# A change to a kernel

A Trainium2 kernel in raw Bass. Each change is traced through the code before it is run; then its result is given, and at the end why.

## The inputs

From the reference program:

~~~python
D_MODEL = 1024
BATCH = 1
SEQ = 256
DEPTH = 1
CHUNK = 64
N_META = 16
BLOCK = math.gcd(N_META, CHUNK)
N_MIXERS = 2
N_LAYERS_A = (DEPTH + N_MIXERS - 1) // N_MIXERS
N_LAYERS_B = DEPTH // N_MIXERS
EPS = 1e-6
D_FF = 2816
A_HEADS = 8
A_DK = D_MODEL // 2 // A_HEADS
A_DV = D_MODEL // A_HEADS
A_CONV = 4
A_QK = A_HEADS * A_DK
A_V = A_HEADS * A_DV
A_COLS = 2 * A_QK + 2 * A_V + 2 * A_HEADS
B_HEADS = 8
B_DK = 128
B_DV = D_MODEL // B_HEADS
B_F = B_HEADS * B_DK
B_I = B_HEADS * B_DV
B_COLS = 2 * B_F + 2 * B_I
DEPTH_2 = 2
HEAD_DIM = 64
N_ATT_HEADS = 8
ATT_WIDTH = N_ATT_HEADS * HEAD_DIM
N_CONV_GROUPS = 8
CONV_WIDTH = 512
MIX_WIDTH = ATT_WIDTH + CONV_WIDTH
IN_COLS = 4 * ATT_WIDTH + 4 * CONV_WIDTH
CONV_K = 3
DILATED_CONFIGS = ((128, 1), (512, 4), (2048, 16))
NUM_BUCKETS = 32
MAX_DISTANCE = 1024
Q_BLOCK = 128
_drawn_inputs = setup_inputs
def setup_inputs(seed=0):
    out = dict(first_inputs(seed))
    for name, value in second_inputs(seed + 1).items():
        if name != "x":
            out[name + "_2"] = value
    return out
def setup_inputs(seed=0):
    import zlib
    import numpy as np
    out = dict(_drawn_inputs(seed))
    spreads = {}
    factors = {'a_conv_b': 3.932, 'rel_bias_2': 3.425, 'post_norm_g_2': 4.11}
    for name, (base, spread) in spreads.items():
        noise = np.random.default_rng([zlib.crc32(name.encode()), seed]).standard_normal(out[name].shape)
        drawn = base * np.exp(spread * noise) if base else spread * noise
        out[name] = __import__('jax').numpy.asarray(drawn.astype(out[name].dtype))
    for name, factor in factors.items():
        out[name] = (out[name] * factor).astype(out[name].dtype)
    return out
~~~

## The kernel

This version passes the check below. Parts that the changes do not touch are left out, as marked.

~~~python
from contextlib import ExitStack
from functools import partial
import numpy as np
import concourse.bass as bass
from concourse import mybir
F32 = mybir.dt.float32
F32R = mybir.dt.float32r
ALU = mybir.AluOpType
ACT = mybir.ActivationFunctionType
AX_X = mybir.AxisListType.X
P = 128
D = 1024
KT = D // P
S = 256
NMETA = 16
T = S + NMETA
DFF = 2816
NF = DFF // P
NH = 8
EPS = 1e-6
NEG = -1.0e30
CH = 1024
NB_FFN = 2 * NF + NF
NB_A = 25 + 8
NB_L = 40
NCHUNK = 2 * NB_FFN + NB_A + 2 * NB_L
NADA = 48
V_NG = 0
V_CW = V_NG + 48
V_CB = V_CW + 32
V_BADA = V_CB + 8
V_PRE = V_BADA + 48
V_POST = V_PRE + 16
V_CW2 = V_POST + 16
V_C = V_CW2 + 24
V_GB = V_C + 8
NVEC = V_GB + 2
C_ID = 0
C_ONE = C_ID + 128
C_MASK = C_ONE + 128
C_EH = C_MASK + 272
C_SEL = C_EH + 64
NCONST = C_SEL + 1024
def bucket_of(rel):
    n = np.abs(rel)
    nf = np.maximum(n, 1).astype(np.float32)
    large = 8 + (np.log(nf / np.float32(8)) / np.float32(np.log(1024 / 8)) * np.float32(8)).astype(np.int32)
    large = np.minimum(large, 15)
    return np.where(rel > 0, 16, 0) + np.where(n < 8, n, large)
def shape_constants():
    c = np.zeros((P, NCONST), np.float32)
    c[:, C_ID:C_ID + 128] = np.eye(128)
    c[:, C_ONE:C_ONE + 128] = 1.0
    p = np.arange(P)[:, None]
    c[:, C_MASK:C_MASK + 272] = np.where(p <= np.arange(272)[None, :], 0.0, NEG)
    for h in range(NH):
        c[:, C_EH + 8 * h + h] = 1.0
        c[h, C_SEL + 128 * h:C_SEL + 128 * (h + 1)] = 1.0
    tab = np.zeros((32, 1024), np.float32)
    rel = np.arange(-255, 256)
    b = bucket_of(rel)
    tab[b, np.arange(511)] = 1.0
    mult = (np.abs(rel) <= 64).astype(np.float64) + (rel % 4 == 0) + (rel % 16 == 0)
    lm = np.where(mult > 0, np.log(np.maximum(mult, 1.0)), NEG)
    tab[0:8, 512:1023] = lm[None, :].astype(np.float32)
    return c, tab
class Eng:
    def __init__(self, sem):
        self.sem, self.n, self.ops, self.seen = sem, 0, [], {}
    def wait(self, *marks):
        for m in marks:
            if m is not None and self.seen.get(id(m[0]), 0) < m[1]:
                self.seen[id(m[0])] = m[1]
                self.ops.append((None, m))
    def __call__(self, fn, *after):
        self.wait(*after)
        self.n += 1
        self.ops.append((fn, (self.sem, 1)))
        return (self.sem, self.n)
    def quiet(self, fn, *after):
        self.wait(*after)
        self.ops.append((fn, None))
    def dma(self, fn, mark, *after):
        self.wait(*after)
        self.ops.append((fn, (mark[0], 16)))
        return mark
    def replay(self, eng):
        for fn, m in self.ops:
            if fn is None:
                eng.wait_ge(m[0], m[1])
            elif m is None:
                fn()
            else:
                fn().then_inc(m[0], m[1])
def build(nc, xT, wst, wada, vec, cst, tab, rb, outT):
    ctx = ExitStack()
    with ctx:
        def sb(name, shape, dt=F32, c=ctx):
            return c.enter_context(nc.sbuf_tensor(name, shape, dt))
        def sem(name):
            return ctx.enter_context(nc.semaphore(name))
        NRAW, NW, NADR = 5, 5, 3
        raw = sb("raw", [P, NRAW, CH])
        w1 = sb("w1", [P, NW, CH], F32R)
        w2 = sb("w2", [P, NW, CH], F32R)
        hT = sb("hT", [P, KT, T])
        u1 = sb("u1", [P, KT, T], F32R)
        u2 = sb("u2", [P, KT, T], F32R)
        yg = sb("yg", [P, KT, T])
        sq = sb("sq", [P, 4, T])
        sqa = sb("sqa", [P, T])
        tmp = sb("tmp", [P, 4, T])
        vc = sb("vc", [P, NVEC])
        cs = sb("cs", [P, NCONST])
        gh = sb("gh", [P, 24])
        cact = sb("cact", [P, KT])
        mod = sb("mod", [P, 48])
        G2 = sb("G2", [P, 2, KT])
        GP2 = sb("GP2", [P, 2, KT])
        sst = sb("sst", [P, 4])
        rst = sb("rst", [P, 4])
        eps3 = sb("eps3", [P, 4])
        diag = sb("diag", [P, T])
        Bt = sb("Bt", [P, NH, 384])
        ps = ctx.enter_context(nc.psum_tensor("ps", [P, 8, 512], F32))
        se = {k: sem("s_" + k) for k in ("pe", "act", "dve", "pool")}
        pe, act, dve, pool = (Eng(se[k]) for k in ("pe", "act", "dve", "pool"))
        sp = Eng(None)
        s_raw = [sem(f"s_raw{i}") for i in range(NRAW)]
        s_ada = [sem(f"s_ada{i}") for i in range(NADR)]
        s_in = [sem(f"s_in{i}") for i in range(6)]
        s_x = [sem(f"s_x{i}") for i in range(4)]
        s_out, s_msk = sem("s_out"), sem("s_msk")
        ident = cs[:, C_ID:C_ID + 128]
        ones = cs[:, C_ONE:C_ONE + 128]
        drt = nc.dram_tensor("bias_rows", [NH, 129 * 513], F32)
        m_vec = sp.dma(partial(nc.sync.dma_start, vc[:, :], vec), (s_in[2], 16))
        m_x = []
        for q in range(4):
            m_x += 2 * [sp.dma(partial(nc.sync.dma_start, hT[:, 2 * q:2 * q + 2, :], xT[:, 2 * q:2 * q + 2, :]),
                               (s_x[q], 16))]
        m_cst = sp.dma(partial(nc.sync.dma_start, cs[:, 0:C_MASK], cst[:, 0:C_MASK]), (s_in[0], 16))
        st = {"load": 0, "split": 0, "use": 0}
        used, split, freed = {}, {}, {}
        landed = {}
        def load():
            c = st["load"]
            st["load"] += 1
            m = (s_raw[c % NRAW], 16 * (c // NRAW + 1))
            landed[c] = sp.dma(partial(nc.sync.dma_start, raw[:, c % NRAW, :], wst[c]), m, freed.get(c - NRAW))
        def advance(upto):
            while st["split"] <= min(upto, NCHUNK - 1):
                c = st["split"]
                st["split"] += 1
                while st["load"] < min(c + NRAW, NCHUNK):
                    load()
                r, a, b = raw[:, c % NRAW, :], w1[:, c % NW, :], w2[:, c % NW, :]
                m = act(partial(nc.scalar.copy, a, r), landed[c], used.get(c - NW))
                split[c] = freed[c] = dve(partial(nc.vector.tensor_tensor, b, r, a.bitcast(F32), ALU.subtract),
                                          m, landed[c], used.get(c - NW))
        def chunk(ahead=True):
            c = st["use"]
            st["use"] += 1
            if ahead:
                advance(c + NW - 1)
            pe.wait(split[c])
            return c
        def done_chunk(c, mark):
            used[c] = mark
        free = {b: None for b in range(8)}
        rot = [0]
        def take():
            b = rot[0] % 4
            rot[0] += 1
            return b
        def tile_products(out, c, kt, x1, x2, first, last, mark):
            o = (kt % 8) * P
            a, b = w1[:, c % NW, o:o + P], w2[:, c % NW, o:o + P]
            pe.quiet(partial(nc.tensor.matmul, out, a, x1, start=first, stop=False))
            pe.quiet(partial(nc.tensor.matmul, out, a, x2, start=False, stop=False))
            f = partial(nc.tensor.matmul, out, b, x1, start=False, stop=last)
            return pe(f) if mark else pe.quiet(f)
        HB = 3
        ready = []
        def head(x1, x2, n, high, low, order=range(KT), hook=None, nb=HB):
            c_ = [chunk(i == 0) for i in range(nb)]
            b_ = [take() for _ in range(nb)]
            pe.wait(*[free[b] for b in b_])
            if high is um1:
                warm(5)
            for i, kt in enumerate(order):
                if hook:
                    hook(i)
                o = kt * P
                pe.wait(high[kt])
                for b, c in zip(b_, c_):
                    for w in (w1, w2):
                        pe.quiet(partial(nc.tensor.matmul, ps[:, b, 0:n], w[:, c % NW, o:o + P], x1[:, kt, :],
                                         start=i == 0 and w is w1, stop=False))
                pe.wait(low[kt])
                for b, c in zip(b_, c_):
                    f = partial(nc.tensor.matmul, ps[:, b, 0:n], w1[:, c % NW, o:o + P], x2[:, kt, :], start=False,
                                stop=i == KT - 1)
                    if i < KT - 1:
                        pe.quiet(f)
                    else:
                        m = pe(f)
                        done_chunk(c, m)
                        ready.append((b, m))
        def block(x1, x2, n, mid=None):
            if ready:
                return ready.pop(0)
            b = take()
            c = chunk()
            pe.wait(free[b])
            for kt in range(KT):
                if mid and kt == KT - 2:
                    mid()
                m = tile_products(ps[:, b, 0:n], c, kt, x1[:, kt, :], x2[:, kt, :], kt == 0, kt == KT - 1,
                                  kt == KT - 1)
            done_chunk(c, m)
            return b, m
        def row_of_tiles(n_out, n_k, x1, x2, n, evac, after):
            t = 0
            c = None
            if n_k == KT:
                head(x1, x2, n, *after)
                for j in range(n_out):
                    evac(j, *block(x1, x2, n, partial(early_sums, n) if j == n_out - 1 else None))
                return
            for j in range(n_out):
                b = take()
                pe.wait(free[b])
                for kt in range(n_k):
                    if j == n_out - 1 and kt == n_k // 2:
                        early_sums(n)
                    pe.wait(after[kt] if j == 0 else None)
                    if t % 8 == 0:
                        c = chunk()
                    end = t % 8 == 7 or kt == n_k - 1
                    m = tile_products(ps[:, b, 0:n], c, t, x1[:, kt, :], x2[:, kt, :], kt == 0, kt == n_k - 1, end)
                    if t % 8 == 7:
                        done_chunk(c, m)
                    t += 1
                evac(j, b, m)
        ad = {"load": 0, "use": 0}
        sb_acc, sb_adr = {}, []
        ada_used, ada_land, acc_m = {}, {}, {}
        def ada_load():
            k = ad["load"]
            ad["load"] += 1
            adr = sb_adr[k // 24]
            ada_land[k] = sp.dma(partial(nc.sync.dma_start, adr[:, k % NADR, :], wada[k]),
                                 (s_ada[k % NADR], 16 * (k // NADR + 1)), ada_used.get(k - NADR))
        def ada_step(acc, guard=None):
            k = ad["use"]
            ad["use"] += 1
            kt, third = (k % 24) // 3, k % 3
            a, w, c = acc[:, 1024 * third:1024 * third + 1024], sb_adr[k // 24][:, k % NADR, :], cact[:, kt:kt + 1]
            if kt == 0:
                m = dve(partial(nc.vector.tensor_scalar, a, w, c, None, ALU.mult), ada_land[k], m_cact, guard)
            else:
                m = dve(partial(nc.vector.scalar_tensor_tensor, a, w, c, a, ALU.mult, ALU.add), ada_land[k],
                        acc_m[third])
            ada_used[k] = acc_m[third] = m
            if ad["load"] % 24:
                ada_load()
        def ada_sums(l, acc):
            b = 5
            for n in range(24):
                ad_q.append((l, n, b, partial(nc.tensor.matmul, ps[:, b, n:n + 1], acc[:, 128 * n:128 * n + 128],
                                              ones[:, 0:1], start=True, stop=True)))
        def warm(count):
            pe.wait(free[4], m_cst)
            for _ in range(count):
                pe.quiet(partial(nc.tensor.matmul, ps[:, 4, 0:128], ones, ones, start=True, stop=True))
        def fill(count):
            for _ in range(min(count, len(ad_q))):
                l, n, b, f = ad_q.pop(0)
                if n == 0:
                    pe.wait(free[b], *acc_m.values())
                if n < 23:
                    pe.quiet(f)
                else:
                    ad["done"] = (l, b, pe(f))
        def ada_bias():
            if "done" in ad:
                l, b, m = ad.pop("done")
                free[b] = mod_m[l] = dve(partial(nc.vector.tensor_tensor, mod[:, 24 * l:24 * l + 24], ps[:, b, 0:24],
                                                 vc[:, V_BADA + 24 * l:V_BADA + 24 * l + 24], ALU.add), m, m_vec)
        ad_q = []
        mod_m = {}
        sqr = [None] * 4
        state = {"rms": None, "sqi": 0}
        def tok_tiles(n):
            return [(0, 128), (128, 256)] + ([(256, 272)] if n == T else [])
        def column_sums(src, n, first, last, *after):
            pe.wait(*after, free[7] if first else None)
            tt = tok_tiles(n)
            for j, (a, e) in enumerate(tt):
                f = partial(nc.tensor.matmul, ps[0:e - a, 7, j:j + 1], src[:, a:e], ones[:, 0:1],
                            start=(first and j == 0), stop=last, skip_group_check=True)
                m = pe(f) if j == len(tt) - 1 else pe.quiet(f)
            state["sum"] = m
            return m
        def square_beside(src, n, k, after):
            i = state["sqi"] % 4
            state["sqi"] += 1
            if k == 0:
                state["sqa"] = act(partial(nc.scalar.activation, sqa[:, 0:n], src, ACT.Square), after,
                                   state.get("sqa_read"))
                return
            q = act(partial(nc.scalar.activation, sq[:, i, 0:n], src, ACT.Square), after, sqr[i])
            if k < KT - 1:
                sqr[i] = state["sqa"] = pool(partial(nc.gpsimd.tensor_tensor, sqa[:, 0:n], sqa[:, 0:n],
                                                     sq[:, i, 0:n], ALU.add), q, state["sqa"])
            else:
                if ad_q:
                    fill(1)
                else:
                    warm(2)
                sqr[i] = column_sums(sq[:, i, :], n, False, True, q)
        def early_sums(n):
            state["sqa_read"] = column_sums(sqa, n, True, False, state["sqa"])
        def rms_broadcast(n):
            tt = tok_tiles(n)
            nt = len(tt)
            m = dve(partial(nc.vector.tensor_scalar, sst[:, 0:2], ps[:, 7, 0:2], 1.0 / D, EPS, ALU.mult, ALU.add),
                    state["sum"], state.get("pow"))
            if nt == 3:
                m = dve(partial(nc.vector.tensor_scalar, sst[0:16, 2:3], ps[0:16, 7, 2:3], 1.0 / D, EPS, ALU.mult,
                                ALU.add))
            free[7] = m
            m = state["pow"] = pool(partial(nc.gpsimd.tensor_tensor, rst[:, 0:nt], sst[:, 0:nt], eps3[:, 0:nt],
                                            ALU.pow), m, m_eps, state.get("diag"))
            if ad_q:
                fill(3)
            else:
                warm(5)
            for j, (a, e) in enumerate(tt):
                q = dve(partial(nc.vector.tensor_scalar, diag[0:e - a, a:e], cs[0:e - a, C_ID:C_ID + e - a],
                                rst[0:e - a, j:j + 1], None, ALU.mult), m, state.get("bc"))
                mm = pe(partial(nc.tensor.matmul, ps[:, 6, a:e], cs[0:e - a, C_ONE:C_ONE + 128],
                                diag[0:e - a, a:e], start=True, stop=True), q, free[6])
            ada_bias()
            state["diag"] = q
            state["bc"] = mm
            return mm
        tmpr = [None] * 4
        ustate = {"use": None}
        um, um1 = {}, {}
        def normalise(n, off, gain, shift, r_mark, h_marks, extra=None):
            out = []
            for k in range(KT):
                i = k % 4
                m = dve(partial(nc.vector.scalar_tensor_tensor,
                    tmp[:, i, 0:n], hT[:, k, off:off + n], gain(k), ps[:, 6, 0:n], ALU.mult, ALU.mult),
                    r_mark, h_marks[k], tmpr[i], extra)
                last = m
                if shift is None:
                    a = act(partial(nc.scalar.copy, u1[:, k, 0:n], tmp[:, i, 0:n]), m, ustate["use"])
                    out.append((k, i, a, None))
                else:
                    a = act(partial(nc.scalar.activation, u1[:, k, 0:n], tmp[:, i, 0:n], ACT.Identity,
                                                                  bias=shift(k)), m, ustate["use"])
                    out.append((k, i, a, shift(k)))
                um1[k] = a
                if k >= 1:
                    low(out, n)
            free[6] = last
            low(out, n)
            return None
        def low(out, n):
            k, i, a, s = out.pop(0)
            if s is None:
                m = dve(partial(nc.vector.tensor_tensor, u2[:, k, 0:n], tmp[:, i, 0:n],
                                                        u1[:, k, 0:n].bitcast(F32), ALU.subtract), a)
            else:
                m = dve(partial(nc.vector.scalar_tensor_tensor, u2[:, k, 0:n], tmp[:, i, 0:n], s,
                                                               u1[:, k, 0:n].bitcast(F32), ALU.add,
                                                               ALU.subtract), a)
            tmpr[i] = m
            um[k] = m
        def sums_of(n, off, h_marks):
            q, sl = {}, {}
            for k in range(KT):
                if k:
                    i = sl[k] = state["sqi"] % 4
                    state["sqi"] += 1
                    q[k] = act(partial(nc.scalar.activation, sq[:, i, 0:n], hT[:, k, off:off + n], ACT.Square),
                               h_marks[k], sqr[i])
                    if k < 5:
                        sqr[i] = acc = pool(partial(nc.gpsimd.tensor_tensor, sqa[:, 0:n], sqa[:, 0:n],
                                                    sq[:, i, 0:n], ALU.add), q[k], acc)
                else:
                    acc = act(partial(nc.scalar.activation, sqa[:, 0:n], hT[:, 0, off:off + n], ACT.Square),
                              h_marks[0], state.get("sqa_read"))
            a, b, c = sl[5], sl[6], sl[7]
            m = dve(partial(nc.vector.tensor_tensor, sq[:, b, 0:n], sq[:, a, 0:n], sq[:, b, 0:n], ALU.add), q[5],
                    q[6])
            m = sqr[a] = sqr[b] = dve(partial(nc.vector.tensor_tensor, sq[:, c, 0:n], sq[:, b, 0:n], sq[:, c, 0:n],
                                              ALU.add), q[7], m)
            state["sqa_read"] = column_sums(sqa, n, True, False, acc)
            sqr[c] = column_sums(sq[:, c, :], n, False, True, m)
            return rms_broadcast(n)
        for _ in range(3):
            load()
        m_eps = pool(partial(nc.gpsimd.memset, eps3[:, :], -0.5))
        m_sst = pool(partial(nc.gpsimd.memset, sst[:, :], 1.0))
        dve.wait(m_sst)
        m_th = act(partial(nc.scalar.activation, tmp[:, 0, 0:8], vc[:, V_C:V_C + 8], ACT.Tanh, scale=0.5), m_vec)
        m_t = dve(partial(nc.vector.scalar_tensor_tensor, tmp[:, 1, 0:8], tmp[:, 0, 0:8], 1.0, vc[:, V_C:V_C + 8],
                                                         ALU.add, ALU.mult), m_th, m_vec)
        m_cact = dve(partial(nc.vector.tensor_scalar, cact[:, :], tmp[:, 1, 0:8], 0.5, None, ALU.mult), m_t)
        for i, g in enumerate((1, 5)):
            m_gh = dve(partial(nc.vector.tensor_scalar, gh[:, 8 * i:8 * i + 8],
                                                                vc[:, V_NG + 8 * g:V_NG + 8 * g + 8],
                                                                0.5, None, ALU.mult))
        tmpr[0] = tmpr[1] = m_cact
        pe.wait(m_cst)
        rbs = sb("rbs", [32, 8])
        ygf = yg[:, :, :].rearrange("p k t -> p (k t)")
        tb, brow = ygf[0:32, 0:1024], ygf[0:8, 1088:1600]
        m_sel = sp.dma(partial(nc.sync.dma_start, cs[0:8, C_SEL:NCONST], cst[0:8, C_SEL:NCONST]), (s_in[1], 16))
        m_msk = sp.dma(partial(nc.sync.dma_start, cs[:, C_MASK:C_EH + 64], cst[:, C_MASK:C_EH + 64]),
                       (s_msk, 16))
        m_tb = sp.dma(partial(nc.sync.dma_start, tb, tab), (s_in[3], 16))
        m_rb = sp.dma(partial(nc.sync.dma_start, rbs[:, :], rb), (s_in[4], 16))
        def bias_rows():
            b = take()
            m = pe(partial(nc.tensor.matmul, ps[0:8, b, 0:512], rbs[:, :], tb[:, 0:512], start=True, stop=True),
                   m_tb, m_rb, free[b])
            m = free[b] = dve(partial(nc.vector.tensor_tensor, brow, ps[0:8, b, 0:512], tb[0:8, 512:1024],
                                                              ALU.add), m)
            dst = bass.AP(tensor=drt, offset=0, ap=[[129 * 513, NH], [513, P], [1, 512]])
            rows_ = brow.unsqueeze(1).broadcast_to([8, P, 512])
            w = sp.dma(partial(nc.sync.dma_start, dst, rows_), (s_in[5], 16), m)
            src = bass.AP(tensor=drt, offset=127, ap=[[512, P], [129 * 513, NH], [1, 384]])
            return w, sp.dma(partial(nc.sync.dma_start, Bt[:, :, :], src), (s_in[5], 32), w)
        br_m = {}
        def ffn(n, gh_of, guard, hm, off):
            fx = ExitStack()
            h1 = sb(f"h1_{n}", [P, NF, n], F32R, fx)
            h2 = sb(f"h2_{n}", [P, NF, n], F32R, fx)
            sb_acc[n] = sb(f"acc_{n}", [P, 3072], F32, fx)
            sb_adr.append(sb(f"adr_{n}", [P, NADR, CH], F32, fx))
            hf = sb(f"hf_{n}", [P, 2, n], F32, fx)
            si = sb(f"si_{n}", [P, 2, n], F32, fx)
            fx.close()
            x1, x2 = u1[:, :, 0:n], u2[:, :, 0:n]
            pend = []
            hfr = [None, None]
            hmk = {}
            acc = sb_acc[n]
            act.wait(guard)
            dve.wait(guard)
            sp.wait(guard)
            for _ in range(NADR):
                ada_load()
            def finish():
                j, m = pend.pop(0)
                i = j % 2
                a = act(partial(nc.scalar.copy, h1[:, j, :], hf[:, i, :]), m)
                hmk[j] = hfr[i] = dve(partial(nc.vector.tensor_tensor, h2[:, j, :], hf[:, i, :],
                                                                 h1[:, j, :].bitcast(F32), ALU.subtract), a)
            head(x1, x2, n, um1, um, nb=2 if n == T else HB)
            for j in range(NF):
                i = j % 2
                if j:
                    ada_step(acc)
                if j == 8 and n == T:
                    br_m.update(zip("rw", bias_rows()))
                bg, mg = block(x1, x2, n)
                s = free[bg] = act(partial(nc.scalar.activation, si[:, i, :], ps[:, bg, 0:n], ACT.Silu), mg, hfr[i])
                bu, mu = block(x1, x2, n)
                m = free[bu] = dve(partial(nc.vector.tensor_tensor, hf[:, i, :], si[:, i, :], ps[:, bu, 0:n],
                                                                   ALU.mult), s, mu, hfr[i])
                pend.append((j, m))
                if len(pend) > 1:
                    finish()
            ustate["use"] = mu
            finish()
            act.wait(br_m["r"])
            def evac(j, b, mk):
                square_beside(ps[:, b, 0:n], n, j, mk)
                if j < 3:
                    ada_step(acc)
                if j == 5:
                    ada_sums(0 if n == T else 1, acc)
                    fill(5)
                free[b] = ygm[j] = act(partial(nc.scalar.mul, yg[:, j, 0:n], ps[:, b, 0:n], gh_of(j)), mk, m_gh)
            ygm = {}
            row_of_tiles(KT, NF, h1, h2, n, evac, hmk)
            return add_back(n, off, ygm, hm)
        def add_back(n, off, ygm, hm, sums=False, last=False):
            r = rms_broadcast(n)
            fill(12)
            res, mul = {}, {}
            def add(k):
                eng, e = (pool, nc.gpsimd) if (sums or last) and k in (1, 3, 5) else (dve, nc.vector)
                res[k] = eng(partial(e.tensor_tensor, hT[:, k, off:off + n], hT[:, k, off:off + n],
                                     yg[:, k, 0:n], ALU.add), mul[k], hm[k])
                if sums:
                    i = state["sqi"] % 4
                    state["sqi"] += 1
                    q = act(partial(nc.scalar.activation, sq[:, i, 0:n], hT[:, k, off:off + n], ACT.Square),
                            res[k], sqr[i])
                    if k == 0:
                        warm(6)
                    sqr[i] = column_sums(sq[:, i, :], n, k == 0, k == KT - 1, q)
            for k in range(KT):
                mul[k] = dve(partial(nc.vector.tensor_tensor, yg[:, k, 0:n], yg[:, k, 0:n], ps[:, 6, 0:n],
                                     ALU.mult), r, ygm[k])
                if k:
                    add(k - 1)
            free[6] = mul[KT - 1]
            add(KT - 1)
            return [res[k] for k in range(KT)]
        def vg(i):
            return lambda k: vc[:, V_NG + 8 * i + k:V_NG + 8 * i + k + 1]
        hm = m_x
        r = sums_of(T, 0, hm)
        advance(1)
        dve.wait(m_vec)
        normalise(T, 0, vg(0), None, r, hm)
        hm = ffn(T, lambda j: gh[:, j:j + 1], None, hm, 0)
        r = sums_of(T, 0, hm)
        normalise(T, 0, vg(2), None, r, hm)
        ax = ExitStack()
        zp = sb("zp", [P, 2, T + 3], F32, ax)
        cv = sb("cv", [P, 2, T], F32, ax)
        qk = sb("qk", [P, 8, T], F32, ax)
        vT = sb("vT", [P, 2, T], F32, ax)
        Vs = sb("Vs", [P, 3, NH, P], F32, ax)
        Wt = sb("Wt", [P, 2, 416], F32, ax)
        SW = sb("SW", [P, 2, 416], F32, ax)
        og = sb("og", [P, NH, S], F32, ax)
        y1 = sb("y1", [P, NH, S], F32R, ax)
        y2 = sb("y2", [P, NH, S], F32R, ax)
        g8 = sb("g8", [8, 6, T], F32, ax)
        rows = sb("rows", [8, 5, S], F32, ax)
        acol = sb("acol", [P, 3, 8], F32, ax)
        ax.close()
        numT = yg
        m_ffn = (pe.sem, pe.n)
        pe_done = m_ffn
        act.wait(pe_done)
        dve.wait(pe_done)
        x1, x2 = u1[:, :, :], u2[:, :, :]
        mz = dve(partial(nc.vector.memset, zp[:, :, 0:3], 0.0))
        act.wait((dve.sem, dve.n))
        head(x1, x2, T, um1, um)
        b, m = block(x1, x2, T)
        gi, fx_, t1, t2, Fc, on = (g8[:, i, :] for i in range(6))
        m_gi = dve(partial(nc.vector.tensor_scalar, gi, ps[0:8, b, 0:T], vc[0:8, V_GB:V_GB + 1], None, ALU.add), m)
        m_f0 = free[b] = dve(partial(nc.vector.tensor_copy, fx_, ps[32:40, b, 0:T]), m)
        cw = lambda tap, j: vc[:, V_CW + 8 * tap + j:V_CW + 8 * tap + j + 1]
        zr = [None, None]
        cvr = [None, None]
        qkm = {}
        vr = [None, None]
        Vm = {}
        def v_transpose(h, mv):
            i = h % 2
            bt = take() if h == NH - 1 else 4 + i
            pe.wait(mv, free[bt])
            for j, (a, e) in enumerate(tok_tiles(T)):
                f = (partial(nc.tensor.transpose, ps[0:e - a, bt, 128 * j:128 * j + 128],
                                                               vT[:, i, a:e], ident))
                m = pe(f) if j == 2 else pe.quiet(f)
            vr[i] = m
            dve(partial(nc.vector.tensor_copy, Vs[:, 0:2, h, :],
                                              ps[:, bt, 0:256].rearrange("p (j v) -> p j v", v=128)), m)
            free[bt] = Vm[h] = dve(partial(nc.vector.tensor_copy, Vs[0:16, 2, h, :], ps[0:16, bt, 256:384]))
        gm = {}
        def log_gates(stage):
            if stage == 0:
                m = dve(partial(nc.vector.tensor_scalar, fx_, fx_, vc[0:8, V_GB + 1:V_GB + 2], None, ALU.add), m_f0)
                gm["ab"] = act(partial(nc.scalar.activation, t1, fx_, ACT.Abs), m)
            elif stage == 1:
                m = act(partial(nc.scalar.activation, t2, t1, ACT.Exp, scale=-1.0), gm["ab"])
                gm["l"] = act(partial(nc.scalar.activation, t1, t2, ACT.Ln, bias=cs[0:8, C_ONE:C_ONE + 1]), m)
            elif stage == 2:
                m = dve(partial(nc.vector.scalar_tensor_tensor, t2, fx_, 0.0, t1, ALU.min, ALU.subtract), gm["l"])
                m_on = dve(partial(nc.vector.memset, on, 1.0))
                m = dve(partial(nc.vector.tensor_tensor_scan, Fc, on, t2, 0.0, ALU.mult, ALU.add), m, m_on)
                gm["a"] = m = dve(partial(nc.vector.tensor_tensor, t1, gi, Fc, ALU.subtract), m, m_gi)
                gm["M"] = dve(partial(nc.vector.tensor_tensor_scan, t2, on, t1, 0.0, ALU.mult, ALU.max), m)
            else:
                gm["nM"] = dve(partial(nc.vector.tensor_scalar, rows[:, 0, :], t2[:, 16:T], -1.0, None, ALU.mult),
                               gm["M"])
                gm["m"] = dve(partial(nc.vector.tensor_tensor, rows[:, 1, :], Fc[:, 16:T], t2[:, 16:T], ALU.add),
                              gm["M"])
        pend_s, pend_v = [], []
        for j in range(8):
            i = j % 2
            b, m = block(x1, x2, T)
            z = act(partial(nc.scalar.copy, zp[:, i, 3:3 + T], ps[:, b, 0:T]), m, zr[i], mz)
            c = free[b] = act(partial(nc.scalar.mul, cv[:, i, :], ps[:, b, 0:T], cw(3, j)), m, cvr[i])
            for tap in range(3):
                c = dve(partial(nc.vector.scalar_tensor_tensor,
                    cv[:, i, :], zp[:, i, tap:tap + T], cw(tap, j), cv[:, i, :], ALU.mult, ALU.add), z, c)
            zr[i] = c
            b, m = block(x1, x2, T)
            if pend_v:
# ... lines 606 to 615 left out
        def gate_block(h):
            b, m = block(x1[:, :, 16:T], x2[:, :, 16:T], S)
            ogm[h] = free[b] = act(partial(nc.scalar.activation, og[:, h, :], ps[:, b, 0:S], ACT.Tanh, scale=0.5), m)
        pe.wait(m_a, free[5])
        for j, (a, e) in enumerate(tok_tiles(T)):
            mt = pe(partial(nc.tensor.transpose, ps[0:e - a, 5, 8 * j:8 * j + 8], t1[:, a:e],
                            cs[0:8, C_ID:C_ID + 8]))
        m_ac = dve(partial(nc.vector.tensor_copy, acol[:, 0:2, :], ps[:, 5, 0:16].rearrange("p (j h) -> p j h", h=8)),
                   mt)
        m_ac = free[5] = dve(partial(nc.vector.tensor_copy, acol[0:16, 2, :], ps[0:16, 5, 16:24]))
        mk = cs[:, C_MASK:C_MASK + 272]
        swr, wtr, numm = [None, None], [None, None], {}
        COL = [(0, 0, 256, 128), (256, 112, 256, 128), (400, 240, 256, 16)]
# ... lines 629 to 632 left out
        def weights(h, b0=4, b1=5):
            i = h % 2
            mb = pe(partial(nc.tensor.matmul, ps[:, b0, 0:S], cs[0:8, C_SEL + 128 * h:C_SEL + 128 * h + 128],
                            rows[:, 0, :], start=True, stop=True), m_nM, free[b0])
            hb, hp = h // 2, 64 * (h % 2)
            pe.wait(free[b1], qkm[hb], qkm[4 + hb])
            for j, (o, ta, te, np_) in enumerate(COL):
                ms = pe(partial(nc.tensor.matmul, ps[0:np_, b1, o:o + te - ta],
                                qk[hp:hp + 64, 4 + hb, 128 * j:128 * j + np_],
                                qk[hp:hp + 64, hb, 16 + ta:16 + te], start=True, stop=True))
            dve(partial(nc.vector.tensor_tensor, Wt[:, i, 0:256], ps[:, b0, 0:256], mk[:, 16:272], ALU.add), mb,
                wtr[i])
# ... lines 645 to 654 left out
        def sums_over_keys(h):
            i, half = h % 2, h // nh_
            pe.wait(swm[h], Vm[h], free[6])
            for j, (o, ta, te, np_) in enumerate(COL):
                mn = pe(partial(nc.tensor.matmul, ps[:, 6, ta:te], Vs[0:np_, j, h, :], SW[0:np_, i, o:o + te - ta],
                                start=j == 0, stop=j == 2))
            numm[h] = free[6] = act(partial(nc.scalar.copy, numT[:, h, 0:S], ps[:, 6, 0:S]), mn)
            pe.wait(free[7] if h % nh_ == 0 else None)
            for j, (o, ta, te, np_) in enumerate(COL):
                md = pe(partial(nc.tensor.matmul, ps[0:8, 7, S * half + ta:S * half + te],
                                cs[0:np_, C_EH + 8 * h:C_EH + 8 * h + 8], SW[0:np_, i, o:o + te - ta],
                                start=h % nh_ == 0 and j == 0, stop=h % nh_ == nh_ - 1 and j == 2,
                                skip_group_check=True))
            swr[i] = md
            if h % nh_ == nh_ - 1:
                return md
        def denominators(half, md):
            np_ = nh_ * (half + 1)
            r = rows[0:np_, 2 + half, :]
            m = free[7] = act(partial(nc.scalar.activation, r, ps[0:np_, 7, S * half:S * half + S], ACT.Abs), md)
            if half:
                m = dve(partial(nc.vector.tensor_copy, rows[0:nh_, 3, :], rows[0:nh_, 4, :]), m)
            else:
                m = dve(partial(nc.vector.tensor_copy, rows[0:nh_, 4, :], r), m)
            m = dve(partial(nc.vector.tensor_tensor, r, r, rows[0:np_, 1, :], ALU.max), m, m_em)
            return dve(partial(nc.vector.reciprocal, r, r), m)
        def output(h, m_r):
            bb, half = 4 + h % 2, h // nh_
            np_ = nh_ * (half + 1)
            mb = pe(partial(nc.tensor.matmul, ps[:, bb, 0:S], cs[0:np_, C_SEL + 128 * h:C_SEL + 128 * h + 128],
                            rows[0:np_, 2 + half, :], start=True, stop=True), m_r, free[bb])
            m = free[bb] = dve(partial(nc.vector.scalar_tensor_tensor,
                numT[:, h, 0:S], numT[:, h, 0:S], 0.5, ps[:, bb, 0:S], ALU.mult, ALU.mult), mb, numm[h])
# ... lines 688 to 694 left out
        def low_y():
            h, a = pend_y.pop(0)
            yw[h] = dve(partial(nc.vector.tensor_tensor, y2[:, h, :], og[:, h, :], y1[:, h, :].bitcast(F32),
                                ALU.subtract), a)
# ... lines 699 to 720 left out
        def last_outputs(i):
            if i == 3:
                output(4, m_r1)
                output(5, m_r1)
            elif 4 <= i < 6:
                output(i + 2, m_r1)
            elif i == 6:
                low_y()
        def evac_mix(gain):
            def evac(j, b, mk_):
                square_beside(ps[:, b, 0:S], S, j, mk_)
                free[b] = ygm[j] = act(partial(nc.scalar.mul, yg[:, j, 0:S], ps[:, b, 0:S], gain(j)), mk_)
            return evac
        row_of_tiles(KT, KT, y1, y2, S, evac_mix(vg(3)), (yw1, yw, range(KT), last_outputs))
        hm = add_back(S, 16, ygm, hm, sums=True)
        r = rms_broadcast(S)
        normalise(S, 16, vg(4), None, r, hm)
        guard = (pe.sem, pe.n)
        hm = ffn(S, lambda j: gh[:, 8 + j:9 + j], guard, hm, 16)
        def layer(l, hm):
# ... lines 741 to 754 left out
            PT = sb(f"PT{l}", [P, 2, 2, S], F32, lx)
# ... lines 756 to 775 left out
            for c4 in range(4):
                c = chunk()
                for kk in range(2):
                    kt = 2 * c4 + kk
                    a, bw = w1[:, c % NW, 512 * kk:512 * kk + 512], w2[:, c % NW, 512 * kk:512 * kk + 512]
                    for tt in range(2):
                        for n_, (xx, ww) in enumerate(((x1, a), (x1, bw), (x2, a))):
                            f = (partial(nc.tensor.matmul,
                                ps[:, 5 + tt, :], xx[:, kt, 128 * tt:128 * tt + 128], ww,
                                start=kt == 0 and n_ == 0, stop=kt == 7 and n_ == 2))
# ... lines 786 to 792 left out
            def silu2(dst, b, m, w, wr=None):
                a = act(partial(nc.scalar.activation, w, ps[:, b, 0:S], ACT.Tanh, scale=0.5), m, wr)
                q = free[b] = dve(partial(nc.vector.scalar_tensor_tensor, dst, w, 1.0, ps[:, b, 0:S], ALU.add,
                                                                         ALU.mult), a)
                return q
            def scores(h):
# ... lines 799 to 801 left out
                for t in range(2):
                    ms = pe(partial(nc.tensor.matmul,
                        ps[:, 4, S * t:S * t + S], qk[hp:hp + 64, hb, 128 * t:128 * t + 128],
                        qk[hp:hp + 64, 4 + hb, :], start=True, stop=True))
                dve.wait(ms, sbr[i], br_m["w"])
                dve(partial(nc.vector.scalar_tensor_tensor, Sb[:, i, 0, :], ps[:, 4, 0:S], 0.125,
# ... lines 808 to 810 left out
                m = dve(partial(nc.vector.tensor_reduce, st_[:, i, 0:2], Sb[:, i, :, :], AX_X, ALU.max,
                                                        negate=True), m)
                for t in range(2):
                    e = act(partial(nc.scalar.activation, Sb[:, i, t, :], Sb[:, i, t, :], ACT.Exp,
# ... lines 815 to 817 left out
            def weights2(h):
                i = h % 2
                r_ = dve(partial(nc.vector.reciprocal, st_[:, i, 4:6], st_[:, i, 2:4]), ex[h])
                for t in range(2):
                    nrm[h] = pool(partial(nc.gpsimd.tensor_scalar, Sb[:, i, t, :], Sb[:, i, t, :],
                                         st_[:, i, 4 + t:5 + t], None, ALU.mult), r_)
            def transposes(h):
                i = h % 2
                pe.wait(free[5], nrm[h])
                for j in range(2):
                    for t in range(2):
                        mt = pe(partial(nc.tensor.transpose,
                            ps[:, 5, S * j + 128 * t:S * j + 128 * t + 128], Sb[:, i, t, 128 * j:128 * j + 128],
                            ident))
                sbr[i] = mt
                ptm[h] = free[5] = act(partial(nc.scalar.copy, PT[:, i, :, :],
                                                          ps[:, 5, :].rearrange("p (j q) -> p j q", q=S)),
                                   mt, ptr[i])
            def values(h):
                i, hp = h % 2, 64 * (h % 2)
                pe.wait(ptm[h], mV, free[6] if hp == 0 else None)
                for j in range(2):
                    mo = pe(partial(nc.tensor.matmul, ps[hp:hp + 64, 6, 0:S], Vt[:, j, 64 * h:64 * h + 64],
                                                         PT[:, i, j, :], start=j == 0, stop=j == 1))
                ptr[i] = mo
                if hp:
                    k = h // 2
                    dve.wait(mx.get(k - 2))
                    m = free[6] = dve(partial(nc.vector.scalar_tensor_tensor,
                        at[:, k % 2, :], sg[:, k, :], 0.5, ps[:, 6, 0:S], ALU.mult, ALU.mult), mo, sgm[k])
                    todo.append(partial(split_mix, k, at[:, k % 2, :], m))
            def split_mix(k, src, m):
                a = act(partial(nc.scalar.copy, m1[:, k, :], src), m)
                mx1[k] = a
                mx[k] = pool(partial(nc.gpsimd.tensor_tensor, m2[:, k, :], src, m1[:, k, :].bitcast(F32),
                                     ALU.subtract), a)
                return mx[k]
# ... lines 855 to 858 left out
            def split_conv(j, m):
                cm["x"] = split_mix(4 + j, cw_[:, 2, :], m)
            wr = None
            first = [2 * h for h in range(NH)]
            for at_ in range(21):
# ... lines 864 to 883 left out
                if part == 0:
                    cm["u"] = free[b] = act(partial(nc.scalar.copy, cw_[:, 0, :], ps[:, b, 0:S]), m, cm.get("cu"))
                elif part == 1:
                    cm["cu"] = free[b] = dve(partial(nc.vector.tensor_tensor, cu[:, 1:S + 1], cw_[:, 0, :],
                                                     ps[:, b, 0:S], ALU.mult), m, cm["u"], cm.get("t"))
                    m = dve(partial(nc.vector.tensor_scalar, cw_[:, 1, :], cu[:, 0:S], cwt(0), None, ALU.mult),
                            cm["cu"])
# ... lines 891 to 894 left out
                elif part == 2:
                    cm["b"] = free[b] = dve(partial(nc.vector.scalar_tensor_tensor, cw_[:, 2, :], cw_[:, 1, :], 0.5,
                                                    ps[:, b, 0:S], ALU.mult, ALU.mult), m, cm["t"], cm.get("x"))
                else:
                    dve.wait(cm.get("p"))
                    wr = silu2(cw_[:, 3, :], b, m, cw_[:, 4, :], wr)
                    m = cm["p"] = pool(partial(nc.gpsimd.tensor_tensor, cw_[:, 2, :], cw_[:, 2, :], cw_[:, 3, :],
# ... lines 902 to 914 left out
        with nc.Block() as blk:
            @blk.sync
            def _(e):
                sp.replay(e)
            @blk.tensor
            def _(e):
                pe.replay(e)
            @blk.vector
            def _(e):
                dve.replay(e)
            @blk.scalar
            def _(e):
                act.replay(e)
            @blk.gpsimd
            def _(e):
                pool.replay(e)
def kernel(x, meta_tokens, norm_gains, ffn_w_in, ffn_w_out, a_w_in, a_conv_w, a_conv_b, a_gate_b, a_w_out,
# ... lines 932 to 935 left out
    A = np.asarray
    def cols(w):
        w = A(w)
        n = w.shape[1] // P
        return w.reshape(KT, P, n, P).transpose(2, 1, 0, 3).reshape(n, P, CH)
    def tiles(w):
        w = A(w)
        k = w.shape[0] // P
        t = w.reshape(k, P, KT, P).transpose(2, 0, 1, 3).reshape(k * KT // 8, 8, P, P)
        return t.transpose(0, 2, 1, 3).reshape(-1, P, CH)
    def ffn_chunks(i):
        g = cols(A(ffn_w_in)[0, i])
        gu = np.stack([g[:NF], g[NF:]], 1).reshape(2 * NF, P, CH)
        return [gu, tiles(A(ffn_w_out)[0, i])]
# ... lines 950 to 967 left out
    def col(v):
        v = A(v)
        return v.reshape(-1, P).T
# ... lines 971 to 981 left out
    aps = [nc.dram_tensor(k, list(v.shape), F32, kind="ExternalInput").ap() for k, v in arrays.items()]
    out = nc.dram_tensor("outT", [P, KT, S], F32, kind="ExternalOutput").ap()
# ... lines 984 to 988 left out
~~~

## The check

Each version is built for the chip and then run in the instruction-level simulator with its race detector on. The run must end, and the outputs must be finite and agree with the reference within bounds. A version can fail by a data race, a semaphore race, a deadlock, NaN or inf, wrong values, a read of memory that it has not written, or a refusal by the build. The simulator fills memory that was never written with NaN and refuses most reads of bytes that still belong to an earlier tile.

## Change 1, to the kernel above

~~~diff
--- before.py
+++ after.py
@@ -120,7 +120,6 @@
         sst = sb("sst", [P, 4])
         rst = sb("rst", [P, 4])
         eps3 = sb("eps3", [P, 4])
-        diag = sb("diag", [P, T])
         Bt = sb("Bt", [P, NH, 384])
         ps = ctx.enter_context(nc.psum_tensor("ps", [P, 8, 512], F32))
         se = {k: sem("s_" + k) for k in ("pe", "act", "dve", "pool")}
@@ -332,18 +331,15 @@
                                 ALU.add))
             free[7] = m
             m = state["pow"] = pool(partial(nc.gpsimd.tensor_tensor, rst[:, 0:nt], sst[:, 0:nt], eps3[:, 0:nt],
-                                            ALU.pow), m, m_eps, state.get("diag"))
+                                            ALU.pow), m, m_eps, state.get("bc"))
             if ad_q:
-                fill(3)
+                fill(2)
             else:
-                warm(5)
+                warm(3)
             for j, (a, e) in enumerate(tt):
-                q = dve(partial(nc.vector.tensor_scalar, diag[0:e - a, a:e], cs[0:e - a, C_ID:C_ID + e - a],
-                                rst[0:e - a, j:j + 1], None, ALU.mult), m, state.get("bc"))
-                mm = pe(partial(nc.tensor.matmul, ps[:, 6, a:e], cs[0:e - a, C_ONE:C_ONE + 128],
-                                diag[0:e - a, a:e], start=True, stop=True), q, free[6])
+                mm = pe(partial(nc.tensor.matmul, ps[:, 6, a:e], rst[0:e - a, j:j + 1].broadcast_to([e - a, P]),
+                                cs[0:e - a, C_ID:C_ID + e - a], start=True, stop=True), m, free[6])
             ada_bias()
-            state["diag"] = q
             state["bc"] = mm
             return mm
         tmpr = [None] * 4
~~~

### Trace

1. The diff, in order.
 - Hunk 1 drops the SBUF tensor `diag` [128, 272] F32. `Bt` and everything after it move down by 1088 bytes.
 - Hunk 2, pool line: the last wait of the `rst` write goes from `state["diag"]` (DVE) to `state["bc"]` (PE).
 - Hunk 2, fillers: `fill(3)` becomes `fill(2)` and `warm(5)` becomes `warm(3)`. These touch `ad_q`, bank 5 and bank 4.
 - Hunk 2, loop: the DVE diagonal build goes. The matmul takes a broadcast `rst` column as stationary operand and the identity as moving operand, writes bank 6, and waits on the pool mark `m`.
 - `state["diag"]` is no longer set.

2. Is the new product the same value? A matmul gives lhsT.T @ rhs. Here lhsT[k, p] = rst[k, j] for all p, and rhs[k, q] = identity. So out[p, q] = rst[q, j], the broadcast formerly made by ones times diag. For the tiles (0,128), (128,256), (256,272), K is 128, 128, 16, with outputs [128,128], [128,128], [128,16]. The values agree.

3. Are the operands legal? Both are F32 in SBUF starting at partition 0, and the output is one bank of PSUM. The stationary operand keeps its partition step in dim 0 and has step 0 in the free dimension. The Trainium skill's SBUF page takes partitions from dim 0 and treats later dims as element steps, which this respects. Fast weight load is off for FP32. Nothing printed speaks against the form, though acceptance of a zero step by the builder is not shown.

4. Is `rst` ordered? The write is `pool(..., m, m_eps, state.get("bc"))`, and the matmul waits on that pool mark. On the next call pool waits on the last PE reader. `bc` is the mark of the last of two or three matmuls, and the tensor engine page says matmuls complete in program order, so it covers them all. On the first call `bc` is None and `rst` has no earlier reader. Both directions are closed. `cs` identity is covered by `pe.wait(m_cst)`.

5. Which ordering left with the DVE step? It waited on the pool mark and the previous `bc`. `sst` is rewritten with `state.get("pow")`, still there. Readers of bank 6 in `normalise` and `add_back` wait on `r`, which is `mm`. Bank 6 is rewritten only after `free[6]`. `Eng.wait` emits a wait whenever a mark exceeds `seen`, so a smaller PE `seen` entry for DVE only makes later explicit waits appear. No printed read loses its order.

6. Space falls, so it is no concern. `warm` writes bank 4 scratch with a `free[4]` wait, so its count does not affect values.

7. Does the count in `fill` matter? `ad_q` carries real work: `ada_sums` queues 24 matmuls, one per column of `ps[:, 5, 0:24]`, and only n == 23 sets `ad["done"]`. Count for the first ffn, before the change:
 - `evac` j == 5: 24 queued, `fill(5)`, 19 left.
 - `square_beside` k == 7: `fill(1)`, 18 left.
 - `rms_broadcast` in `add_back`: `fill(3)`, 15 left.
 - `add_back`: `fill(12)`, 3 left.
 - `sums_of(T, 0, hm)` then `rms_broadcast`: `fill(3)`, 0 left; `done` is set, and `ada_bias` reads bank 5 into `mod[:, 0:24]` and sets `free[5]`.
 The old count comes out exactly at zero.

8. After the change: 24, 19, 18, then `fill(2)` gives 16, `fill(12)` gives 4, and the next `rms_broadcast` takes 2. Columns 22 and 23 remain and `done` is absent, so `ada_bias` does nothing. Columns 0 to 21 sit unread in bank 5.

9. Who touches bank 5 next? The mixer does. `v_transpose` uses `4 + i` for every h but `NH - 1`, which is bank 5 for odd h, and waits on `free[bt]`, which was never updated for the pending sums. It writes columns 0 to 383. Later come the gate transposes into `ps[0:e - a, 5, ...]`, `weights` with `b1=5`, and `output` with `bb = 4 + h % 2`. `output(7, m_r1)` runs at hook i == 5 and writes `ps[:, 5, 0:256]` with start=True. Every one of the 22 stored sums is overwritten.

10. When do the last two run? In `evac_mix`, `square_beside` at k == 7 finds `ad_q` non-empty and runs `fill(1)`, n = 22. Then `rms_broadcast` inside `add_back` asks for 2, gets n = 23, and `done` is set. `ada_bias` then adds `ps[:, 5, 0:24]` to the bias. On the printed lines columns 0 to 21 are the denominator broadcast left by `output(7)`, not modulation sums. Lines 699 to 720 are left out and could hold another `fill`, but any fill there comes after the `v_transpose` writes of bank 5, so it could not restore the sums.

11. What do n = 22 and 23 read? `acc_272` was released by `fx.close()` and its region is reused. Offsets from the region start: h1 and h2 take 2 × 23936 = 47872, so `acc` columns 2816 to 3071 are at 59136 to 60160. In the mixer zp through y2 sum to 58776 and `g8` follows up to 65304, barring padding. So partitions 0 to 7 of those columns hold `gi` and `fx_`, a second corruption, finite.

12. Is it a race as well? The late bank 5 matmul n = 22 has no wait of its own. The last printed bank 5 reader is the DVE op of `output(7)`. The PE has since waited on `yw1[7]` and `yw[7]` in `head`, and those derive from that result. The `g8` writes to `gi` and `fx_` are DVE ops far earlier than DVE marks the PE has waited on. Printed lines order both.

13. The second ffn has the same count: 24 − 5 − 1 − 2 − 12 = 4 pending on entry to the layers. Any `rms_broadcast` at the layer head takes 2 and leaves 2, while layer V products and `transposes` use bank 5. `mod[:, 24:48]` is then spoiled likewise. The layer head (741 to 754) is left out, so where `mod_m` is looked up is unseen; a lookup before the late `ada_bias` would be a missing key or an unordered read.

14. Weighing: the broadcast rewrite is sound and its waits close. The smaller `fill` leaves two modulation sums outstanding across a reuse of bank 5 and of the `acc` bytes. This is certain on every schedule, since `ad_q` is consumed at build time. The modulation vector would be finite but unrelated to the reference, so wrong values are forecast. A race or a stop of the build through the unseen use of `mod_m` ranks behind.

Verdict before the run: it gives wrong values (chance of passing: 4 in 100).

### Result

The version read memory that it had not written, or went out of bounds.

~~~text
RuntimeError: Attempt to read data for sbuf tensor acc_272 (id: 30) accessed memory that's potentially conflicting with
  - g8 (line 99, 
~~~

## Trying a fix

Steps 8 and 11 found this. The message, cut after "line 99,", names `acc_272` read over `g8`: the late `ada_sums` products, 22 and 23, run after `g8` took those bytes. `fill(2)` is at fault; restoring `fill(3)` empties both queues in time, at one place.

~~~diff
--- before.py
+++ after.py
@@ -334,5 +334,5 @@
                                             ALU.pow), m, m_eps, state.get("bc"))
             if ad_q:
-                fill(2)
+                fill(3)
             else:
                 warm(3)
~~~

Each queue of 24 again goes 5, 1, 3, 12, 3 and ends at zero before `acc_272` and bank 5 are reused, so `ada_bias` reads whole sums. The broadcast product, the `bc` wait and `warm(3)` stay. The build accepted the zero step, since the message comes from the run. What remains is a value or ordering fault that the early stop hid; `rst` is closed both ways, so that weighs little. Chance of passing: 92 in 100.

The patched version passed the check.

The run confirms that the fault lay in the count and that the broadcast product agrees in the simulator; the patched version was not run on a chip. The patch cures the fault. It gives up the cut to `fill(2)`; `fill(14)` for `fill(12)` in `add_back` would keep it, with 18 − 2 − 14 − 2 = 0. "empties both queues in time" guesses for the second ffn: its last drain lies in left-out lines, and that queue reads `acc_256`, not `acc_272`.

## Why change 1 failed

The deciding rule is the stated check, as the message applies it: most reads through one tensor of bytes that another tensor holds are refused, this matmul's among them. The kernel before the change was protected by its drain count, with the waits on `pe_done` that put the mixer's ACT and DVE writes after the drained reads: 24 − 5 − 1 − 3 − 12 − 3 = 0, the last three in the `rms_broadcast` of `sums_of(T, 0, hm)`, before the mixer writes its tensors. That n = 22 is the refused read is likely. A chip would be harmed (not run): the code makes the late sums read gate values, and columns 0 to 21 of bank 5 are overwritten too.

The trace in hindsight. Step 11 had the right bytes and the right tensor but closed with "a second corruption, finite". It took for granted that a stale read only yields a bad number, though the check as printed refuses it. Step 14 then ranked the values at the end of the run first, although the refused read comes before `ada_bias` reads anything of bank 5.

The counts of steps 7, 8 and 10 and the sum of 58776 bytes hold. The bank 5 overwrite of step 9 is a real second fault. In the patched version the queue is empty before `v_transpose` touches bank 5, so it is gone there. The leftover of step 13 goes too, if the layer head holds an `rms_broadcast`, as is likely: three are left after `add_back`, and it takes three.

To carry over. When a change alters how many deferred matmuls are drained at a filler point, recount the queue down to the first place where the bytes they read are written under another name, or where the bank that holds their sums is written again. In this checker, a leftover that reads retaken bytes is in most cases a refused read before it is a wrong value.
